# Attention pipeline: one extra trip of lag for the sliding-window blocks across PE, ACT and DVE, with the DVE work reordered in that half

A Trainium2 kernel in raw Bass, reviewed for correctness before it was run.

## The reference

~~~python
import jax, jax.numpy as jnp
from jax import lax
import numpy as np
D_MODEL = 1024
BATCH = 1
SEQ = 512
DEPTH = 2
N_META = 16
BLOCK = 128
WINDOW = 128
ROPE_THETA = 10000.0
EPS = 1e-6
NEG = -1e30
SWA_HEADS = 8
SWA_KV_HEADS = 2
SWA_HEAD_DIM = 64
SWA_GROUP = SWA_HEADS // SWA_KV_HEADS
MLA_HEADS = 8
MLA_Q_RANK = 256
MLA_KV_RANK = 128
MLA_NOPE_DIM = 64
MLA_ROPE_DIM = 32
MLA_V_DIM = 64
MLA_QK_DIM = MLA_NOPE_DIM + MLA_ROPE_DIM
SWA_Q_W = SWA_HEADS * SWA_HEAD_DIM
SWA_KV_W = SWA_KV_HEADS * SWA_HEAD_DIM
MLA_OUT_W = MLA_HEADS * MLA_V_DIM
MIX_W = SWA_Q_W + MLA_OUT_W
IN_W = SWA_Q_W + 2 * SWA_KV_W + MLA_Q_RANK + MLA_KV_RANK + MLA_ROPE_DIM
D_FF = -(-8 * D_MODEL // (3 * 256)) * 256
kernel_name = "hymba_swa_sink_mla_hybrid"
def rmsnorm(x, g):
    xf = x.astype(jnp.float32)
    y = xf * lax.rsqrt(jnp.mean(xf * xf, axis=-1, keepdims=True) + EPS)
    return (y * g.astype(jnp.float32)).astype(x.dtype)
def rope(x, pos):
    d = x.shape[-1]
    inv = ROPE_THETA ** (-jnp.arange(0, d, 2, dtype=jnp.float32) / d)
    ang = pos[:, None] * inv[None, :]
    cos = jnp.cos(ang)[:, None, :]
    sin = jnp.sin(ang)[:, None, :]
    xf = x.astype(jnp.float32)
    x1, x2 = xf[..., : d // 2], xf[..., d // 2:]
    return jnp.concatenate([x1 * cos - x2 * sin, x2 * cos + x1 * sin], -1).astype(x.dtype)
def swa_sink_attention(q, k, v, sinks, key_valid):
    B, T, _, D = q.shape
    nb = T // BLOCK
    qb = q.reshape(B, nb, BLOCK, SWA_KV_HEADS, SWA_GROUP, D)
    kb = k.reshape(B, nb, BLOCK, SWA_KV_HEADS, D)
    vb = v.reshape(B, nb, BLOCK, SWA_KV_HEADS, D)
    prev = lambda a: jnp.concatenate([jnp.zeros_like(a[:, :1]), a[:, :-1]], axis=1)
    kw = jnp.concatenate([prev(kb), kb], axis=2)
    vw = jnp.concatenate([prev(vb), vb], axis=2)
    s = jnp.einsum("bnqhgd,bnkhd->bhgnqk", qb, kw,
                   preferred_element_type=jnp.float32) * (D ** -0.5)
    qpos = jnp.arange(T).reshape(nb, BLOCK)
    kpos = jnp.concatenate([qpos - BLOCK, qpos], axis=1)
    kv_ok = key_valid.reshape(nb, BLOCK)
    kv_ok = jnp.concatenate(
        [jnp.concatenate([jnp.zeros((1, BLOCK), bool), kv_ok[:-1]], 0), kv_ok], 1)
    diff = qpos[:, :, None] - kpos[:, None, :]
    mask = (diff >= 0) & (diff < WINDOW) & kv_ok[:, None, :]
    s = jnp.where(mask, s, NEG)
    sink = jnp.broadcast_to(
        sinks.astype(jnp.float32).reshape(SWA_KV_HEADS, SWA_GROUP)[None, :, :, None, None, None],
        s.shape[:-1] + (1,))
    p = jax.nn.softmax(jnp.concatenate([s, sink], axis=-1), axis=-1)[..., :-1]
    o = jnp.einsum("bhgnqk,bnkhd->bnqhgd", p.astype(v.dtype), vw)
    return o.reshape(B, T, SWA_HEADS * D)
def causal_block_attention(q, k, v, key_valid):
    B, T, H, dqk = q.shape
    nb = T // BLOCK
    scale = dqk ** -0.5
    qb = jnp.moveaxis(q.reshape(B, nb, BLOCK, H, dqk), 1, 0)
    kpos = jnp.arange(T)
    def one_block(args):
        qblk, i = args
        s = jnp.einsum("bqhd,bkhd->bhqk", qblk, k,
                       preferred_element_type=jnp.float32) * scale
        qpos = i * BLOCK + jnp.arange(BLOCK)
        mask = (kpos[None, :] <= qpos[:, None]) & key_valid[None, :]
        p = jax.nn.softmax(jnp.where(mask, s, NEG), axis=-1)
        return jnp.einsum("bhqk,bkhd->bqhd", p.astype(v.dtype), v)
    o = lax.map(one_block, (qb, jnp.arange(nb)))
    return jnp.moveaxis(o, 0, 1).reshape(B, T, H * v.shape[-1])
def setup_inputs(seed: int = 0) -> dict:
    key = jax.random.key(seed)
    ks = jax.random.split(key, 20)
    f32 = jnp.float32
    nrm = lambda k, shape, scale: jax.random.normal(k, shape, f32) * scale
    gain = lambda k, shape: 1.0 + 0.02 * jax.random.normal(k, shape, f32)
    return {
        "x": nrm(ks[0], (BATCH, SEQ, D_MODEL), 1.0),
        "meta_tokens": nrm(ks[1], (N_META, D_MODEL), 1.0),
        "attn_norm": gain(ks[2], (DEPTH, D_MODEL)),
        "w_in": nrm(ks[3], (DEPTH, D_MODEL, IN_W), D_MODEL ** -0.5),
        "q_norm": gain(ks[4], (DEPTH, MLA_Q_RANK)),
        "w_q_up": nrm(ks[5], (DEPTH, MLA_Q_RANK, MLA_HEADS * MLA_QK_DIM), MLA_Q_RANK ** -0.5),
        "kv_norm": gain(ks[6], (DEPTH, MLA_KV_RANK)),
        "w_kv_up": nrm(ks[7], (DEPTH, MLA_KV_RANK, MLA_HEADS * (MLA_NOPE_DIM + MLA_V_DIM)),
                        MLA_KV_RANK ** -0.5),
        "sinks": nrm(ks[8], (DEPTH, SWA_HEADS), 1.0),
        "out_norm_swa": gain(ks[9], (DEPTH, SWA_Q_W)),
        "out_norm_mla": gain(ks[10], (DEPTH, MLA_OUT_W)),
        "w_o": nrm(ks[11], (DEPTH, MIX_W, D_MODEL), MIX_W ** -0.5),
        "ffn_norm": gain(ks[12], (DEPTH, D_MODEL)),
        "w_gate": nrm(ks[13], (DEPTH, D_MODEL, D_FF), D_MODEL ** -0.5),
        "w_up": nrm(ks[14], (DEPTH, D_MODEL, D_FF), D_MODEL ** -0.5),
        "w_down": nrm(ks[15], (DEPTH, D_FF, D_MODEL), D_FF ** -0.5),
        "final_norm": gain(ks[16], (D_MODEL,)),
    }
def reference(x, meta_tokens, attn_norm, w_in, q_norm, w_q_up, kv_norm, w_kv_up, sinks,
              out_norm_swa, out_norm_mla, w_o, ffn_norm, w_gate, w_up, w_down, final_norm):
    B, S, D = x.shape
    front = (-N_META) % BLOCK
    back = (-S) % BLOCK
    T = front + N_META + S + back
    h = jnp.concatenate([
        jnp.zeros((B, front, D), x.dtype),
        jnp.broadcast_to(meta_tokens.astype(x.dtype)[None], (B, N_META, D)),
        x,
        jnp.zeros((B, back, D), x.dtype)], axis=1)
    idx = jnp.arange(T)
    key_valid = (idx >= front) & (idx < front + N_META + S)
    pos = (idx - front).astype(jnp.float32)
    o1 = SWA_Q_W
    o2 = o1 + SWA_KV_W
    o3 = o2 + SWA_KV_W
    o4 = o3 + MLA_Q_RANK
    o5 = o4 + MLA_KV_RANK
    for l in range(DEPTH):
        u = rmsnorm(h, attn_norm[l])
        proj = u @ w_in[l]
        q_a = rope(proj[..., :o1].reshape(B, T, SWA_HEADS, SWA_HEAD_DIM), pos)
        k_a = rope(proj[..., o1:o2].reshape(B, T, SWA_KV_HEADS, SWA_HEAD_DIM), pos)
        v_a = proj[..., o2:o3].reshape(B, T, SWA_KV_HEADS, SWA_HEAD_DIM)
        out_a = swa_sink_attention(q_a, k_a, v_a, sinks[l], key_valid)
        q_b = (rmsnorm(proj[..., o3:o4], q_norm[l]) @ w_q_up[l]).reshape(
            B, T, MLA_HEADS, MLA_QK_DIM)
        kv_b = (rmsnorm(proj[..., o4:o5], kv_norm[l]) @ w_kv_up[l]).reshape(
            B, T, MLA_HEADS, MLA_NOPE_DIM + MLA_V_DIM)
        k_rope = rope(proj[..., o5:][:, :, None, :], pos)
        q_full = jnp.concatenate(
            [q_b[..., :MLA_NOPE_DIM], rope(q_b[..., MLA_NOPE_DIM:], pos)], axis=-1)
        k_full = jnp.concatenate(
            [kv_b[..., :MLA_NOPE_DIM],
             jnp.broadcast_to(k_rope, (B, T, MLA_HEADS, MLA_ROPE_DIM))], axis=-1)
        v_b = kv_b[..., MLA_NOPE_DIM:]
        out_b = causal_block_attention(q_full, k_full, v_b, key_valid)
        mix = jnp.concatenate([rmsnorm(out_a, out_norm_swa[l]),
                               rmsnorm(out_b, out_norm_mla[l])], axis=-1)
        h = h + mix @ w_o[l]
        u = rmsnorm(h, ffn_norm[l])
        h = h + (jax.nn.silu(u @ w_gate[l]) * (u @ w_up[l])) @ w_down[l]
    h = rmsnorm(h, final_norm)
    start = front + N_META
    return h[:, start:start + S]
_drawn_inputs = setup_inputs
def setup_inputs(seed=0):
    import zlib
    import numpy as np
    out = dict(_drawn_inputs(seed))
    spreads = {}
    factors = {'q_norm': 5.653,
     'kv_norm': 2.779,
     'sinks': 3.827,
     'out_norm_swa': 3.731,
     'out_norm_mla': 3.743,
     'ffn_norm': 4.056,
     'final_norm': 2.84}
    for name, (base, spread) in spreads.items():
        noise = np.random.default_rng([zlib.crc32(name.encode()), seed]).standard_normal(out[name].shape)
        drawn = base * np.exp(spread * noise) if base else spread * noise
        out[name] = __import__('jax').numpy.asarray(drawn.astype(out[name].dtype))
    for name, factor in factors.items():
        out[name] = (out[name] * factor).astype(out[name].dtype)
    return out
~~~

## The kernel before

This version passed the check below.

Parts that the change does not touch are left out, as marked.

~~~python
from contextlib import ExitStack
import numpy as np
import concourse.bass as bass
from concourse import mybir
F32 = mybir.dt.float32
F32R = mybir.dt.float32r
ALU = mybir.AluOpType
ACT = mybir.ActivationFunctionType
AX = mybir.AxisListType
P = 128
D_MODEL = 1024
DEPTH = 2
N_META = 16
SEQ = 512
T = N_META + SEQ
NB = SEQ // P
EPS = 1e-6
NEG = -1e30
HEADS = 8
SWA_DIM = 64
Q_RANK = 256
KV_RANK = 128
NOPE = 64
ROPE = 32
V_DIM = 64
SWA_SCALE = SWA_DIM ** -0.5
MLA_SCALE = (NOPE + ROPE) ** -0.5
D_FF = -(-8 * D_MODEL // (3 * 256)) * 256
KT = D_MODEL // P
FT = D_FF // P
UNIT = KT * P
CHUNK = T // 2
U_IN, U_KV, U_Q, U_O, U_GU, U_DOWN = 0, 10, 11, 13, 21, 21 + 2 * FT
DOWN_PARTS = (6, 6, 5, 5)
DOWN_AT = (0, 6, 12, 17)
UNITS = U_DOWN + KT * len(DOWN_PARTS)
RAW, SPLIT = 4, 2
O_UNITS = [(0, 0), (2, 0), (0, 1), (2, 1), (4, 0), (6, 0), (4, 1), (6, 1)]
S_RING, PT_BANK, O_BANK = 4, 5, 7
S_LONG = 512 - (T - P)
STAT_AT, ROOT_AT, MIX_AT = 42, 47, 49
META_AT, META_BANK = (1, 14), 4
PROJ = ["kva", "S1", "kr", "qa0", "qa1", "Skv", "KRS", "ka", "Sq", "q0", "q1", "q2", "q3", "va",
        "n0", "n1", "n2", "n3", "VA", "V0", "V1", "VM", "H0", "H1", "H2", "H3", "H4", "H5", "H6", "H7"]
ACT_DRAIN = ["n0", "n1", "n2", "n3"]
DRAIN = ["S1", "kva"] + [name for name in PROJ[2:] if name not in ACT_DRAIN]
UNIT_OF = {"kva": 0, "kr": 1, "qa0": 2, "qa1": 3, "ka": 4, "q0": 5, "q1": 6, "q2": 7, "q3": 8, "va": 9}
A_G = len(PROJ)
A_O = A_G + 2
A_F = A_O + KT
A_D = A_F + 2 * FT + 1
ACCS = A_D + KT
STAT_TILES = [KT, 1, 2, 4, 4, KT]
ST_ATTN, ST_KV, ST_Q, ST_SWA, ST_MLA, ST_FFN = range(6)
STATS = len(STAT_TILES)
C_ID, C_ONES, C_SEL, C_MASK, C_COS, C_SIN, C_TBL = 0, 128, 256, 320, 576, 576 + T, 576 + 2 * T
C_END = 576 + 3 * T
G_ATTN, G_FFN, G_Q, G_KV, G_SWA, G_MLA, G_SINK, G_LAYER = 0, 8, 16, 18, 19, 23, 27, 35
G_FINAL = DEPTH * G_LAYER
def build(nc, xT, consts, gains, w_in, w_kv, w_q, w_o, w_gate, w_up, w_down, out):
    ctx = ExitStack()
    with ctx:
# ... lines 63 to 70 left out
        def sem(name):
            return ctx.enter_context(nc.semaphore(name))
# ... lines 73 to 142 left out
        ps = ctx.enter_context(nc.psum_tensor("ps", [P, 8, 512], F32))
# ... lines 144 to 202 left out
            if L == DEPTH:
                return acc0(DEPTH)
            return acc0(L) + (PROJ.index(names[k]) if k in names else A_G + k - ST_SWA if k < ST_FFN else A_F + 1)
        def wait_sum_read(eng, L, k):
            if stat(L, k):
                eng.wait_ge(acc_ready, (stat_acc(L, k - 1) if k else stat_acc(L - 1, STATS - 1)) + 1)
        def wait_used(eng, n, it=0):
            L, r = divmod(n, UNITS)
            if r >= U_DOWN:
                m, x = divmod(r - U_DOWN, 4)
                if x < 3:
                    eng.wait_ge(unit_used, it * 3 + (3 * (KT * L + m) + x + 1))
                else:
                    eng.wait_ge(acc_ready, it + (acc0(L) + A_D + m + 1))
                return
            if r >= U_GU:
                j = r - U_GU
                a = A_F + (j + 1 if j else 0)
            elif r >= U_O:
                m0, half = O_UNITS[r - U_O]
                if not half:
                    eng.wait_ge(o_half_used, 4 * L + sum(1 - y for _, y in O_UNITS[:r - U_O]) + 1)
                    return
                a = A_O + m0 + 1
            else:
                a = PROJ.index({U_KV: "VM", U_Q: "H3", U_Q + 1: "H7"}.get(r) or
                               next(k for k, u in UNIT_OF.items() if u == r))
            eng.wait_ge(acc_ready, it * 4 + (acc0(L) + a + 1))
        def first(L):
            return 0 if L < DEPTH - 1 else N_META
        def chunks(L):
            return [(0, CHUNK), (CHUNK, CHUNK)] if L < DEPTH - 1 else [(N_META, SEQ)]
        def acc_view(slot, L, lo=0, hi=P):
            if slot == "pT":
                return ps[lo:hi, PT_BANK:PT_BANK + 2, 0:CHUNK] if L < DEPTH - 1 else ps[lo:hi, PT_BANK, 0:SEQ]
            if L < DEPTH - 1:
                return ps[lo:hi, 2 * slot:2 * slot + 2, 0:CHUNK]
            return ps[lo:hi, 2 * slot, 0:SEQ]
        def tok_view(tile, L):
            if L < DEPTH - 1:
                return tile.rearrange("p (c n) -> p c n", c=2)
            return tile[:, N_META:T]
        def f32(ap):
            return ap.bitcast(F32)
        def drain_rank(name):
            return DRAIN.index(name) + 1
        def attn_blocks():
            for g in range(2):
                for p in range(4):
                    for half in range(2):
                        head = p + 4 * half if g == 0 else 2 * p + half
                        for b in range(NB):
                            yield g, head, b, p, half
        BLOCKS = list(attn_blocks())
        GB = len(BLOCKS) // 2
        def key_range(g, b):
            diag = N_META + P * b
            if g == 0 and b:
                return diag - P, 2 * P, [b - 1, b], False
            return 0, diag + P, list(range(b + 1)), True
        def s_view(g, b, n):
            if g and b == NB - 1:
                return ps[:, 3:5, :].rearrange("p c n -> p (c n)")[:, S_LONG:S_LONG + n]
            return ps[:, b, 0:n]
        def turned(U, x, w=1):
            g, _, b, _, _ = BLOCKS[U % len(BLOCKS)]
            if g and b == NB - 1:
                return ps[:, 4:6, :].rearrange("p c n -> p (c n)")[:, 512 - P + P * x:512 - P + P * (x + w)]
            return ps[:, PT_BANK + 1 - U % 2, P * x:P * (x + w)]
        def pieces(g, b):
            _, _, blocks, meta = key_range(g, b)
            return [0] * meta + [N_META * meta + P * x for x in range(len(blocks))]
        def mix_tile(part, t):
            if t < 4:
                return (mix_hi_a if part == "hi" else mix_lo_a)[:, t, :]
            return (mix_hi_b if part == "hi" else mix_lo_b)[:, t - 4, :]
        def mix_part(dve, L, t, f):
            dve.wait_ge(mixh_ready, L * KT + t + 1)
            dve.tensor_tensor(mix_tile("lo", t)[:, f:], oT[:, t, f:], f32(mix_tile("hi", t)[:, f:]), ALU.subtract)\
               .then_inc(mix_ready, 1)
        def ffn_u(dve, u_part, L, m, f):
            g = L * G_LAYER + G_FFN + m
            dve.wait_ge(drained, acc0(L) + A_O + m + 1)
            u_part(m, gn[:, g:g + 1], f, 2 * KT * L + KT + m)
        block = ctx.enter_context(nc.Block())
        @block.sync
        def _(sp):
            def load(n, src, width=UNIT, it=0):
                slot = n % RAW
                if n >= RAW:
                    sp.wait_ge(lo_ready, it * 4 + (n - RAW + 1))
                sp.dma_start(raw[:, slot, 0:width], src).then_inc(raw_landed[slot], 16)
            for k in range(KT):
                if k == 0:
                    sp.dma_start(gn[:, :], gains).then_inc(consts_landed, 16)
                sp.dma_start(h[:, k, :], xT[k]).then_inc(h_landed[k], 16)
                if k in (1, 4):
                    n = 0 if k == 1 else 1
                    load(n, w_in[0, n])
            sp.dma_start(cst[:, :], consts).then_inc(consts_landed, 16)
            for L in range(DEPTH):
                n0 = unit0(L)
                for j in range(2 if L == 0 else 0, 10):
                    load(n0 + j, w_in[L, j])
                load(n0 + U_KV, w_kv[L])
                for j in range(2):
                    load(n0 + U_Q + j, w_q[L, j])
                for j in range(KT):
                    load(n0 + U_O + j, w_o[L, j])
                with sp.Fori(0, FT // 2) as i:
                    for c in range(4):
# ... lines 314 to 323 left out
        def _(pool):
            def sums(L, k):
# ... lines 326 to 329 left out
                for j in range(STAT_TILES[k]):
                    pool.wait_ge(sq_made, made0(L, k) + j + 1)
                    pool.wait_ge(sq_added, a0 + j + 1)
                    src = first_sq[:, j, :] if L == 0 and k == ST_ATTN else sq[:, :]
                    pool.tensor_tensor(sq_sum[:, f:], sq_sum[:, f:], src[:, f:], ALU.add).then_inc(sq_added, 1)
            def product(f, L, par, step=0):
# ... lines 336 to 356 left out
        def _(act):
# ... lines 358 to 369 left out
                act.activation(u_hi[:, m, f:], h[:, m, f:], ACT.Copy, scale=gain).then_inc(uh_ready, 1)
            def root(L, k, dst, f=0):
                act.wait_ge(var_ready, stat(L, k) + 1)
                act.activation(dst[:, f:], var[:, f:], ACT.Sqrt).then_inc(r_ready, 1)
            def latent_squares(L, j, k, jj):
                act.wait_ge(drained, acc0(L) + drain_rank(["kva", "qa0", "qa1"][j]))
                square(c_raw[:, j, :], L, k, jj)
            def latent_hi(L, j):
                act.wait_ge(latent_ready, 3 * L + j + 1)
                act.activation(c_hi[:, j, :], c_raw[:, j, :], ACT.Copy).then_inc(ch_ready, 1)
            def rotary_keys(L, j):
                act.wait_ge(drained, acc0(L) + drain_rank("KRS"))
                act.activation(k_mla[64:P, 2 * j:2 * j + 2, :], kr_sum.unsqueeze(1).broadcast_to([64, 2, T]),
                               ACT.Copy).then_inc(krope_ready, 1)
            def nope(L, j):
                a = PROJ.index(f"n{j}")
                act.wait_ge(acc_ready, acc0(L) + a + 1)
                s = a % 4
                for e in range(2):
                    ins = act.activation(k_mla[0:64, 2 * j + e, :].rearrange("p (c n) -> p c n", c=2),
                                         ps[64 * e:64 * e + 64, 2 * s:2 * s + 2, 0:CHUNK], ACT.Copy)
                ins.then_inc(n_copied, 1)
            def swap(L, name, scale, before):
                a = PROJ.index(name)
                s = a % 4
                act.wait_ge(acc_ready, acc0(L) + a + 1)
                if before:
                    act.wait_ge(drained, acc0(L) + drain_rank(before))
                for qd in range(4):
                    o = 32 * (qd ^ 1)
                    ins = act.activation(swapped[o:o + 32, :].rearrange("p (c n) -> p c n", c=2),
                                         ps[32 * qd:32 * qd + 32, 2 * s:2 * s + 2, 0:CHUNK],
                                         ACT.Copy, scale=scale)
                ins.then_inc(swap_ready, 1)
            def attention(L):
                u0, f = L * len(BLOCKS), first(L)
                def copy_pT(i):
                    g, _, b, _, _ = BLOCKS[i]
                    U = u0 + i
                    w = len(pieces(g, b))
                    act.wait_ge(pT_done, U + 1)
                    if U >= 2:
                        act.wait_ge(pv_done, U - 1)
                    act.activation(pT[:, U % 2, 0:w * P], turned(U, 0, w), ACT.Copy).then_inc(pT_copied, 1)
                def exponential(i):
                    g, _, b, _, _ = BLOCKS[i]
                    U = u0 + i
                    n = key_range(g, b)[1] + (1 if g == 0 else 0)
                    c = U % S_RING
                    act.wait_ge(max_ready, U + 1)
                    if U >= S_RING:
                        act.wait_ge(pT_done, U - S_RING + 1)
                    act.activation(probs[:, c, 0:n], s_view(g, b, n), ACT.Exp, bias=neg_max[:, c:c + 1],
                                   accum_out=row_sum[:, c:c + 1]).then_inc(exp_ready, 1)
                for i in range(len(BLOCKS) + 4):
                    if 3 <= i < len(BLOCKS) + 3:
                        copy_pT(i - 3)
                    if i < len(BLOCKS):
                        exponential(i)
                    for g in range(2 if L < DEPTH - 1 else 0):
                        if i == META_AT[g] + 2:
                            meta_exponential(L, g)
                    if i >= 13 and (i - 13) % 8 == 0:
                        pair_squares(L, (i - 13) // 8)
                    if i == ROOT_AT:
                        root(L, ST_SWA, r_kv, f)
                    if i >= MIX_AT + 1 and (i - MIX_AT - 1) % 2 == 0 and (i - MIX_AT - 1) // 2 < 4:
                        mix_part(L, (i - MIX_AT - 1) // 2)
                pair_squares(L, 7)
            def pair_squares(L, p):
                act.wait_ge(o_copied, L * 8 + p + 1)
                if p % 4 == 0 and L < DEPTH - 1:
                    act.wait_ge(m_dve, 20 * L + 10 * (p // 4 + 1))
                square(oT[:, p, first(L):], L, ST_SWA + p // 4, p % 4, first(L))
            def mix_part(L, t):
                f = first(L)
                act.wait_ge(mixf_ready, L * KT + t + 1)
                act.activation(mix_tile("hi", t)[:, f:], oT[:, t, f:], ACT.Copy).then_inc(mixh_ready, 1)
            def meta_exponential(L, g):
                w = N_META + (1 if g == 0 else 0)
                act.wait_ge(m_dve, 20 * L + 10 * g + 4)
                act.activation(ms[:, :, 0:w], ms[:, :, 0:w], ACT.Exp).then_inc(m_exp, 1)
            hi(0)
            for m in range(KT):
                if m == 0:
                    act.wait_ge(consts_landed, 16)
                act.wait_ge(h_landed[m], 16)
                gained(m, gn[:, G_ATTN + m:G_ATTN + m + 1], 0)
                act.activation(first_sq[:, m, :], h[:, m, :], ACT.Square).then_inc(sq_made, 1)
                if m == 3:
                    hi(1)
            for L in range(DEPTH):
                n0, f = unit0(L), first(L)
                gl = L * G_LAYER
                hi(n0 + 2)
                root(L, ST_ATTN, r_main)
                hi(n0 + 3)
                latent_squares(L, 0, ST_KV, 0)
                hi(n0 + 4)
                latent_squares(L, 1, ST_Q, 0)
                hi(n0 + 5)
                latent_squares(L, 2, ST_Q, 1)
                root(L, ST_KV, r_kv)
                hi(n0 + 6)
                swap(L, "ka", 1.0, None)
                for j in range(4):
                    hi(n0 + 7 + j)
                    swap(L, f"q{j}", SWA_SCALE, "ka" if j == 0 else f"q{j - 1}")
                    if j == 0:
                        root(L, ST_Q, r_q)
                    if j == 2:
                        for c in range(3):
                            latent_hi(L, c)
                    rotary_keys(L, j)
                hi(n0 + 11)
                for j in range(4):
                    nope(L, j)
                hi(n0 + 12)
                hi(n0 + 13)
# ... lines 489 to 527 left out
                def down(m, step=0, at_m=None, last=False):
                    at_m = m if at_m is None else at_m
                    for c in range(4):
                        n = n0 + U_DOWN + 4 * m + 2 + c
                        if last and c >= 2:
                            if L == DEPTH - 1:
                                continue
# ... lines 535 to 549 left out
        def _(dve):
# ... lines 551 to 638 left out
                dve.tensor_reduce(mrow[:, 1, :], ms[:, :, 0:w], AX.X, ALU.add).then_inc(m_dve, 1)
                dve.wait_ge(m_dve, n0 + 5)
                dve.reciprocal(mrow[:, 2, :], mrow[:, 1, :]).then_inc(m_dve, 1)
                dve.wait_ge(m_dve, n0 + 6)
                dve.tensor_tensor(ms[:, :, 0:N_META], ms[:, :, 0:N_META],
                                  mrow[:, 2, :].unsqueeze(2).broadcast_to([N_META, HEADS, N_META]),
                                  ALU.mult).then_inc(m_dve, 1)
            def meta_turned(L, g):
                dve.wait_ge(m_pe, 3 * (2 * L + g) + 2)
                dve.tensor_copy(mpT[:, :], ps[0:N_META, META_BANK, 256:256 + HEADS * N_META]).then_inc(m_dve, 1)
            def meta_out(L, g):
                dve.wait_ge(m_pe, 3 * (2 * L + g) + 3)
                dve.tensor_copy(oT[:, 4 * g:4 * g + 4, 0:N_META],
                                ps[:, META_BANK, 384:384 + 4 * N_META].rearrange("p (t n) -> p t n", t=4))\
                   .then_inc(m_dve, 2)
            def attention(L):
                u0, f = L * len(BLOCKS), first(L)
                def put_sink(i):
                    g, head, b, _, _ = BLOCKS[i]
                    n = key_range(g, b)[1]
                    col = L * G_LAYER + G_SINK + head
                    dve.wait_ge(s_ready, u0 + i + 1)
                    dve.tensor_copy(ps[:, b, n:n + 1], gn[:, col:col + 1]).then_inc(sink_put, 1)
                def row_max(i):
                    g, head, b, _, _ = BLOCKS[i]
                    U = u0 + i
                    n = key_range(g, b)[1]
                    c = U % S_RING
                    dve.wait_ge(s_ready, U + 1)
                    if g == 0:
                        n += 1
                        dve.wait_ge(sink_put, L * GB + i + 1)
                    if U >= S_RING:
                        dve.wait_ge(exp_ready, U - S_RING + 1)
                    dve.tensor_reduce(neg_max[:, c:c + 1], s_view(g, b, n), AX.X, ALU.max, negate=True)\
                       .then_inc(max_ready, 1)
                def invert(i):
                    U = u0 + i
                    c = U % S_RING
                    dve.wait_ge(exp_ready, U + 1)
                    if U >= S_RING:
                        dve.wait_ge(p_ready, U - S_RING + 1)
                    dve.reciprocal(inv_sum[:, c:c + 1], row_sum[:, c:c + 1]).then_inc(inv_ready, 1)
                def normalise(i):
                    g, _, b, _, _ = BLOCKS[i]
                    U = u0 + i
                    c = U % S_RING
                    dve.wait_ge(inv_ready, U + 1)
                    cols = probs[:, c, 0:key_range(g, b)[1]]
                    dve.tensor_scalar(cols, cols, inv_sum[:, c:c + 1], None, ALU.mult).then_inc(p_ready, 1)
                def copy_o(p):
                    dve.wait_ge(pv_done, u0 + 8 * p + 8)
                    dve.tensor_copy(oT[:, p, N_META:], ps[:, O_BANK, :]).then_inc(o_copied, 1)
                put_sink(0)
                for i in range(len(BLOCKS) + 4):
                    if i >= 12 and (i - 12) % 8 == 0:
                        copy_o((i - 12) // 8)
                    if i < len(BLOCKS):
                        row_max(i)
                    if 1 <= i <= len(BLOCKS):
                        invert(i - 1)
                    if i + 1 < GB:
                        put_sink(i + 1)
                    if 1 <= i <= len(BLOCKS):
                        normalise(i - 1)
                    for g in range(2 if L < DEPTH - 1 else 0):
                        for step, work in ((1, meta_masked), (3, meta_probs), (5, meta_turned), (8, meta_out)):
                            if i == META_AT[g] + step:
                                work(L, g)
                    if i == STAT_AT:
                        mean_square(L, ST_SWA, acc0(L) + A_G, "pT", 4 * P, L, part=0)
                    if STAT_AT < i <= STAT_AT + 4:
                        mean_square(L, ST_SWA, acc0(L) + A_G, "pT", 4 * P, L, part=i - STAT_AT)
                    if i >= MIX_AT and (i - MIX_AT) % 2 == 0 and (i - MIX_AT) // 2 < 4:
                        mix_full(L, (i - MIX_AT) // 2)
                    if i >= MIX_AT + 3 and (i - MIX_AT - 3) % 2 == 0 and (i - MIX_AT - 3) // 2 < 4:
                        mix_part(dve, L, (i - MIX_AT - 3) // 2, f)
                copy_o(7)
            def mix_full(L, t):
                f, g = first(L), t // 4
                gain = gn[:, L * G_LAYER + G_SWA + t:][:, 0:1]
                if t % 4 == 0:
                    dve.wait_ge(r_ready, stat(L, ST_SWA + g) + 1)
                dve.scalar_tensor_tensor(out=oT[:, t, f:], in0=oT[:, t, f:], scalar=gain, in1=(r_kv, r_q)[g][:, f:],
                                         op0=ALU.mult, op1=ALU.mult).then_inc(mixf_ready, 1)
            lo(0)
            dve.wait_ge(consts_landed, 16)
            for m in range(KT):
                dve.wait_ge(h_landed[m], 16)
                u_part(m, gn[:, G_ATTN + m:G_ATTN + m + 1], 0, m)
                if m == 3:
                    lo(1)
            dve.wait_ge(consts_landed, 32)
            dve.tensor_copy(ident_r[:, :], ident).then_inc(masks_ready, 1)
            dve.tensor_copy(mask_r[:, :], cst[:, C_MASK:C_MASK + 2 * P]).then_inc(masks_ready, 1)
            for L in range(DEPTH):
                n0, a0, f = unit0(L), acc0(L), first(L)
                gl = L * G_LAYER
                mean_square(L, ST_ATTN, a0 + PROJ.index("S1"), 1, D_MODEL, 0, a0 + 1)
                lo(n0 + 2)
                dve.wait_ge(r_ready, stat(L, ST_ATTN) + 1)
                scaled(L, "kva", c_raw[:, 0, :], r_main[:, :]).then_inc(drained, 1)
                dve.tensor_tensor(tbl_r[64:P, :], tbl[64:P, :], r_main[64:P, :], ALU.mult).then_inc(tables_ready, 1)
                dve.tensor_tensor(cos_r[:, :], cos_t, r_main[:, :], ALU.mult).then_inc(tables_ready, 1)
                dve.tensor_tensor(sin_r[:, :], sin_t, r_main[:, :], ALU.mult).then_inc(tables_ready, 1)
                dve.wait_ge(tables_ready, 3 * L + 3)
                s = proj_wait(L, "kr")
                dve.tensor_tensor(two(kr_t[0:64, :]), bank(s, 0, 64), two(tbl_r[64:P, :]), ALU.mult)\
                   .then_inc(drained, 1)
                lo(n0 + 3)
                scaled(L, "qa0", c_raw[:, 1, :], r_main[:, :]).then_inc(drained, 1)
                lo(n0 + 4)
                scaled(L, "qa1", c_raw[:, 2, :], r_main[:, :]).then_inc(drained, 1)
                lo(n0 + 5)
                mean_square(L, ST_KV, a0 + PROJ.index("Skv"), PROJ.index("Skv") % 4, KV_RANK, 0)
                s = proj_wait(L, "KRS")
                dve.tensor_copy(two(kr_sum), bank(s, 64, P)).then_inc(drained, 1)
                lo(n0 + 6)
                rotate(L, "ka", k_swa[:, :], 1.0, 0)
                mean_square(L, ST_Q, a0 + PROJ.index("Sq"), PROJ.index("Sq") % 4, Q_RANK, 0)
# ... lines 759 to 778 left out
                for j in range(HEADS):
                    if j == HEADS - 1:
                        dve.wait_ge(n_copied, len(ACT_DRAIN) * (L + 1))
                    s = proj_wait(L, f"H{j}")
                    dve.scalar_tensor_tensor(out=two(q_mla[:, j, :]), in0=bank(s), scalar=MLA_SCALE, in1=two(tbl),
                                             op0=ALU.mult, op1=ALU.mult)\
                       .then_inc(drained, 1 if j < HEADS - 1 else 1 + len(ACT_DRAIN))
                    if j % 4 == 3:
                        lo(n0 + 13 + j // 4)
# ... lines 788 to 842 left out
                def down(m, step=0, it=None, last=False):
                    for c in range(4):
                        n = n0 + U_DOWN + 4 * m + 2 + c
                        if last and c >= 2:
                            if L < DEPTH - 1:
                                lo(n)
# ... lines 849 to 876 left out
        def _(pe):
            def split_products(outs, n, tiles, rhs, begin, end):
                for x, (j, k, m_cols) in enumerate(tiles):
                    wh = w_hi[:, n % SPLIT, j:j + m_cols]
                    wl = w_lo[:, n % SPLIT, j:j + m_cols]
                    for y, (w, r) in enumerate(((wh, rhs[0]), (wh, rhs[1]), (wl, rhs[0]))):
                        for o, (c, cn) in outs:
                            mm = pe.matmul(o, w, (r(k) if callable(r) else r[:, k, :])[:, c:c + cn], start=begin and x == 0 and y == 0,
                                           stop=end and x == len(tiles) - 1 and y == 2)
                return mm
            def acc_outs(slot, L, m_cols=P):
# ... lines 888 to 898 left out
            def project(L):
                n0, a0 = unit0(L), acc0(L)
                for a, name in enumerate(PROJ):
                    slot = a % 4
                    if a >= 4:
                        before = PROJ[:a - 3]
                        pe.wait_ge(drained, a0 + max(drain_rank(x) for x in before if x in DRAIN))
                        if "n0" in before:
                            pe.wait_ge(n_copied, len(ACT_DRAIN) * L + sum(x in ACT_DRAIN for x in before))
                    if name in UNIT_OF:
                        n = n0 + UNIT_OF[name]
# ... lines 910 to 917 left out
                    elif name in ("S1", "Skv", "Sq"):
                        if a == 1 and L == 0:
                            pe.wait_ge(consts_landed, 32)
                        statistics(L, {"S1": ST_ATTN, "Skv": ST_KV, "Sq": ST_Q}[name], slot, 0)
# ... lines 922 to 976 left out
            def meta_scores(L, g):
                if g:
                    pe.wait_ge(m_dve, 20 * L + 10)
                for head in range(HEADS):
                    mm = pe.matmul(ps[0:N_META, META_BANK, 32 * head:32 * head + N_META],
                                   q_rows(g, head, 0, N_META), k_rows(g, head, 0, N_META), start=True, stop=True)
                    if g == 0 and head == HEADS // 2 - 1:
                        mm.then_inc(m_half, 1)
                        pe.wait_ge(m_half, L + 1)
# ... lines 986 to 996 left out
                    p, half = (head % 4, head // 4) if g == 0 else (head // 2, head % 2)
                    c = 384 + N_META * p
                    mm = pe.matmul(ps[64 * half:64 * half + 64, META_BANK, c:c + N_META],
                                   v_rows(g, head, None), mpT[:, N_META * head:N_META * head + N_META],
                                   start=True, stop=True)
                mm.then_inc(m_pe, 1)
            def attention(L):
                u0 = L * len(BLOCKS)
                def scores(i):
                    g, head, b, _, _ = BLOCKS[i]
                    U = u0 + i
                    k0, n, _, _ = key_range(g, b)
                    if i >= S_RING:
                        pe.wait_ge(exp_ready, U - S_RING + 1)
                        if g and b == NB - 1:
                            pe.wait_ge(pT_copied, U - S_RING + 1)
                    q = q_rows(g, head, N_META + P * b, P)
                    if i == GB + NB - 1 and L < DEPTH - 1:
                        pe.wait_ge(m_dve, 20 * L + 20)
                    if g and b == NB - 1:
                        pe.matmul(ps[:, 3, S_LONG:512], q, k_rows(g, head, 0, n - P), start=True, stop=True)
                        pe.matmul(ps[:, 4, 0:P], q, k_rows(g, head, n - P, P), start=True, stop=False)
                        out_, m0 = ps[:, 4, 0:P], P
                    else:
                        pe.matmul(ps[:, b, 0:n], q, k_rows(g, head, k0, n), start=True, stop=False)
                        masked = min(n, 2 * P) if g == 0 else P
                        out_, m0 = ps[:, b, n - masked:n], 2 * P - masked
                    pe.matmul(out_, ident_r[:, :], mask_r[:, m0:2 * P], start=False, stop=True)\
                      .then_inc(s_ready, 1)
                def turn(i):
                    g, _, b, _, _ = BLOCKS[i]
                    U = u0 + i
                    pe.wait_ge(p_ready, U + 1)
                    if i >= 2:
                        pe.wait_ge(pT_copied, U - 1)
                    for x, c in enumerate(pieces(g, b)):
                        mm = pe.transpose(turned(U, x), probs[:, U % S_RING, c:c + P], ident)
                    mm.then_inc(pT_done, 1)
                def outputs(i):
                    g, head, b, p, half = BLOCKS[i]
                    U = u0 + i
                    _, _, blocks, meta = key_range(g, b)
                    pe.wait_ge(pT_copied, U + 1)
                    if i % 8 == 0 and U:
                        pe.wait_ge(o_copied, U // 8)
                    o = ps[64 * half:64 * half + 64, O_BANK, P * b:P * b + P]
                    c0 = P if meta else 0
                    if meta:
                        pe.matmul(o, v_rows(g, head, None), pT[0:N_META, U % 2, 0:P], start=True, stop=False)
                    for x, kb in enumerate(blocks):
                        mm = pe.matmul(o, v_rows(g, head, kb), pT[:, U % 2, c0 + P * x:c0 + P * x + P],
                                       start=x == 0 and not meta, stop=x == len(blocks) - 1)
                    mm.then_inc(pv_done, 1)
                scores(0)
                for i in range(len(BLOCKS) + 4):
                    if 2 <= i < len(BLOCKS) + 2:
                        turn(i - 2)
                    if i + 1 < len(BLOCKS):
                        scores(i + 1)
                    if i >= 4:
                        outputs(i - 4)
                    for g in range(2 if L < DEPTH - 1 else 0):
                        for step, work in ((0, meta_scores), (4, meta_turn), (7, meta_outputs)):
                            if i == META_AT[g] + step:
                                work(L, g)
                    if i == STAT_AT:
                        pe.wait_ge(pT_copied, u0 + STAT_AT - 1)
                        statistics(L, ST_SWA, "pT", L)
                        pe.wait_ge(drained, acc0(L) + A_G + 1)
            for L in range(DEPTH):
                n0, a0 = unit0(L), acc0(L)
                project(L)
                pe.wait_ge(drained, a0 + A_G)
                pe.wait_ge(masks_ready, 2)
                pe.wait_ge(krope_ready, 4 * (L + 1))
                attention(L)
                def unit(n, slot, tiles, rhs, begin, end, step=0):
                    pe.wait_ge(lo_ready, step + (n + 1))
                    split_products(acc_outs(slot, L), n, tiles, rhs, begin, end)\
                        .then_inc(acc_ready if end else unit_used, 1)
                whole = [(k * P, k, P) for k in range(KT)]
                mix = (lambda t: mix_tile("hi", t), lambda t: mix_tile("lo", t))
                pe.wait_ge(mix_ready, L * KT + 4)
                for j, (m0, half) in enumerate(O_UNITS):
                    n = n0 + U_O + j
                    pe.wait_ge(lo_ready, n + 1)
                    for k in range(4):
                        if half:
                            pe.wait_ge(mix_ready, L * KT + 4 + k + 1)
                        for m in (m0, m0 + 1):
                            if not half and k == 0 and m >= 4:
                                pe.wait_ge(drained, a0 + A_O + m - 3)
                            if not half and k == 0 and m == 3:
                                pe.wait_ge(o_copied, 8 * L + 8)
                            mm = split_products(acc_outs(m % 4, L), n,
                                                [((4 * (m - m0) + k) * P, 4 * half + k, P)], mix,
                                                half == 0 and k == 0, half == 1 and k == 3)
                            if half and k == 3:
                                mm.then_inc(acc_ready, 1)
                    if not half:
                        mm.then_inc(o_half_used, 1)
                    if j == 0:
                        statistics(L, ST_MLA, "pT", L)
                        pe.wait_ge(drained, a0 + A_G + 2)
                a1 = a0 + A_F
                for j, i_acc in enumerate((0, 2, 3, 4)):
                    if i_acc < 4:
                        pe.wait_ge(drained, a0 + A_O + 4 + i_acc + 1)
                    if j == 0:
                        pe.wait_ge(lo_ready, n0 + U_GU + 1)
                        for k in range(KT):
                            pe.wait_ge(u_ready, 2 * KT * L + KT + k + 1)
                            mm = split_products(acc_outs(0, L), n0 + U_GU, [whole[k]], (u_hi, u_lo), k == 0,
                                                k == KT - 1)
                        mm.then_inc(acc_ready, 1)
                        pe.wait_ge(drained, a0 + A_O + 4 + 2)
# ... lines 1113 to 1161 left out
def _tiles(w, k_tiles):
    L, K, M = w.shape
# ... lines 1164 to 1170 left out
def kernel(x, meta_tokens, attn_norm, w_in, q_norm, w_q_up, kv_norm, w_kv_up, sinks,
# ... lines 1172 to 1200 left out
    args = [nc.dram_tensor(k, a.shape, mybir.dt.from_np(a.dtype), kind="ExternalInput").ap()
            for k, a in arrays.items()]
    args.append(nc.dram_tensor("out_t", (KT, P, SEQ), F32, kind="ExternalOutput").ap())
# ... lines 1204 to 1207 left out
~~~

## The change

The attention loop software-pipelines 64 blocks over three engines. The sliding-window half has an additional sink write on DVE. A helper `due(i, lag)` gives blocks of that half one more trip before each later stage (invert and normalise, transpose, copy of P^T, output product, copy-out, squares), while the MLA half keeps its old lags. On DVE the invert of an older block now comes before the row maximum and its normalise after it, so dependent small operations have other work between them. At the seam between the halves, each stage handles two blocks in one trip to return to the shorter lag.

~~~diff
--- before.py
+++ after.py
@@ -254,8 +254,11 @@
                         for b in range(NB):
                             yield g, head, b, p, half
         BLOCKS = list(attn_blocks())
         GB = len(BLOCKS) // 2
+        def due(i, lag):
+            return [x for x in (i - lag - 1, i - lag)
+                    if 0 <= x < len(BLOCKS) and i == x + lag + (x < GB)]
         def key_range(g, b):
             diag = N_META + P * b
             if g == 0 and b:
                 return diag - P, 2 * P, [b - 1, b], False
@@ -421,17 +424,18 @@
                         act.wait_ge(pT_done, U - S_RING + 1)
                     act.activation(probs[:, c, 0:n], s_view(g, b, n), ACT.Exp, bias=neg_max[:, c:c + 1],
                                    accum_out=row_sum[:, c:c + 1]).then_inc(exp_ready, 1)
                 for i in range(len(BLOCKS) + 4):
-                    if 3 <= i < len(BLOCKS) + 3:
-                        copy_pT(i - 3)
+                    for x in due(i, 3):
+                        copy_pT(x)
                     if i < len(BLOCKS):
                         exponential(i)
                     for g in range(2 if L < DEPTH - 1 else 0):
                         if i == META_AT[g] + 2:
                             meta_exponential(L, g)
-                    if i >= 13 and (i - 13) % 8 == 0:
-                        pair_squares(L, (i - 13) // 8)
+                    for x in due(i, 6):
+                        if x % 8 == 7:
+                            pair_squares(L, x // 8)
                     if i == ROOT_AT:
                         root(L, ST_SWA, r_kv, f)
                     if i >= MIX_AT + 1 and (i - MIX_AT - 1) % 2 == 0 and (i - MIX_AT - 1) // 2 < 4:
                         mix_part(L, (i - MIX_AT - 1) // 2)
@@ -690,18 +694,25 @@
                     dve.wait_ge(pv_done, u0 + 8 * p + 8)
                     dve.tensor_copy(oT[:, p, N_META:], ps[:, O_BANK, :]).then_inc(o_copied, 1)
                 put_sink(0)
                 for i in range(len(BLOCKS) + 4):
-                    if i >= 12 and (i - 12) % 8 == 0:
-                        copy_o((i - 12) // 8)
-                    if i < len(BLOCKS):
+                    for x in due(i, 5):
+                        if x % 8 == 7:
+                            copy_o(x // 8)
+                    if i <= GB:
+                        for x in due(i, 1):
+                            invert(x)
                         row_max(i)
-                    if 1 <= i <= len(BLOCKS):
-                        invert(i - 1)
-                    if i + 1 < GB:
-                        put_sink(i + 1)
-                    if 1 <= i <= len(BLOCKS):
-                        normalise(i - 1)
+                        for x in due(i, 1):
+                            normalise(x)
+                        if i + 1 < GB:
+                            put_sink(i + 1)
+                    else:
+                        if i < len(BLOCKS):
+                            row_max(i)
+                        for x in due(i, 1):
+                            invert(x)
+                            normalise(x)
                     for g in range(2 if L < DEPTH - 1 else 0):
                         for step, work in ((1, meta_masked), (3, meta_probs), (5, meta_turned), (8, meta_out)):
                             if i == META_AT[g] + step:
                                 work(L, g)
@@ -1048,14 +1059,14 @@
                                        start=x == 0 and not meta, stop=x == len(blocks) - 1)
                     mm.then_inc(pv_done, 1)
                 scores(0)
                 for i in range(len(BLOCKS) + 4):
-                    if 2 <= i < len(BLOCKS) + 2:
-                        turn(i - 2)
+                    for x in due(i, 2):
+                        turn(x)
                     if i + 1 < len(BLOCKS):
                         scores(i + 1)
-                    if i >= 4:
-                        outputs(i - 4)
+                    for x in due(i, 4):
+                        outputs(x)
                     for g in range(2 if L < DEPTH - 1 else 0):
                         for step, work in ((0, meta_scores), (4, meta_turn), (7, meta_outputs)):
                             if i == META_AT[g] + step:
                                 work(L, g)
~~~

## The check

The check is the build for the chip, then a run in the instruction-level simulator with its race detector on. The run must end, and the outputs must be finite and agree with the reference within bounds. The ways it can end:

A. it passes
B. a data race: two accesses to the same memory (SBUF, PSUM or DRAM) that nothing orders, a PSUM bank conflict among them
C. a semaphore race: a wait that different increments can meet, or an increment or clear that is not ordered with a wait and can change what the wait sees
D. deadlock or hang: instructions wait on each other for ever, whether the build finds the cycle, the simulator stops, or the run times out
E. NaN or inf turns up in an output or on the way
F. wrong values: finite, but they differ from the reference by more than the check allows
G. a read of memory that was never written or still holds another tile's data, or an access out of bounds
H. the build refuses the kernel: no space, an operand or instruction that the hardware rules do not allow, or a check of the builder such as low-precision accumulation
I. the chip stops the program with an error

## The review, before the run

**Schedule.** `BLOCKS` has 64 entries and `GB` is 32. `due(i, lag)` runs x < 32 at trip x+lag+1 and x ≥ 32 at trip x+lag. Each block appears once, and blocks 31 and 32 share trip 32+lag. The last output is x = 63 at trip 67, inside `range(68)`. `copy_o(7)` and `pair_squares(L, 7)` would fall at trips 68 and 69, so only the explicit tail calls run them. Increment totals are unchanged.

**Steady state of group 0.**
- At trip i, DVE runs `invert(i-2)`, `row_max(i)`, `normalise(i-2)`, `put_sink(i+1)`. The invert needs exp(i-2), which needs turn(i-6) from PE trip i-3. This is safe.
- PE runs `turn(i-3)`, `scores(i+1)`, `outputs(i-5)`. The scores need exp(i-3), which depends on nothing later.
- ACT runs `copy_pT(i-4)`, needing turn(i-4) and outputs(i-6), both in PE trip i-1. This is safe.
- `outputs(8q)` at trip 8q+5 needs `copy_o(q-1)`, at the start of DVE trip 8q+5, which needs outputs(8q-1) from PE trip 8q+4. This is safe.

**Buffers.**
- `probs`, `row_sum`, `neg_max` and `inv_sum` are rings of four. `pT_done`, `exp_ready` and `p_ready` still guard them by block number, independent of trip.
- The `pT` pair is guarded by `act.wait_ge(pv_done, U - 1)`. The transpose banks 5 and 6 are guarded by `pe.wait_ge(pT_copied, U - 1)`.
- The sink write waits for `s_ready`, and the row maximum waits for `sink_put`.
- No ordering was dropped, so a data race is unlikely. Arithmetic and shapes are untouched.

**Meta work.** It sits at trips 1 to 9 and 14 to 22. Its `m_dve`, `m_exp` and `m_pe` order still resolves, because each stage needs only earlier trips of the other engines.

**Seam, the place deserving least trust.** A long MLA block (g = 1, b = 3) spreads its scores over banks 3 and 4, and its transposes use banks 4 and 5. `scores` therefore has an extra wait: `if g and b == NB - 1: pe.wait_ge(pT_copied, U - S_RING + 1)`. The first such block is 35, which `scores(i + 1)` issues at PE trip 34. With u0 = 0 the wait is `pT_copied >= 32`, so `copy_pT(31)` must have finished.

PE trip 34 in program order:
1. `due(34, 2)` gives [31, 32], so `turn(31)` and `turn(32)` run. The latter needs copy(30), which needs outputs(28) from trip 33. Both complete.
2. `scores(35)` waits for `pT_copied >= 32`.
3. `due(34, 4)` gives [29], so `outputs(29)` comes after `scores(35)`.

On ACT, `due(35, 3)` gives [31, 32], so `copy_pT(31)` opens trip 35. Its waits are `pT_done >= 32`, met by turn(31), and `pv_done >= 30`. The second needs outputs 0 to 29. PE has issued only outputs 0 to 28 when it stops, so `pv_done` stands at 29.

The cycle is closed: `scores(35)` waits for copy(31), copy(31) waits for outputs(29), and outputs(29) stands behind `scores(35)` in PE's stream. PE does not step past a blocked wait. In the shown code `outputs` is the only incrementer of `pv_done`, and `copy_pT` the only one of `pT_copied`. DVE soon runs out of scores as well.

The old schedule did not have this cycle. `outputs(29)` ran at PE trip 33, one trip ahead of `scores(35)`. Later long blocks stay safe under lag 4: `scores(39)` at trip 38 needs copy(35), which needs outputs(33) from trip 37. Only the first long block follows blocks with the longer lag.

Nothing in layer 0 before this point looks able to fail first. Issuing `outputs(29)` before `scores(35)` in that trip, or letting group 0's outputs catch up one trip earlier, would break the cycle.

Chances: A 3%, B 2%, C 1%, D 92%, E 0.5%, F 0.5%, G 0.5%, H 0.5%, I 0%.

Forecast: D.

## The result

The version deadlocked.

~~~text
DeadlockException: Deadlock detected!
simulate(): machine quiescent with 6 timeline(s) still parked — deadlock:
  core 0 I-149: parked on SemWait { wait: SyncWait { sync_type: semaphore, id: 114, ant_name: Some("lo_ready"), wait_mode: sem_ge_imm, wait_value: Some(16), wait_reg: None }, receive_overhead_ns: 0 }
  core 0 I-2725: parked on SemWait { wait: SyncWait { sync_type: semaphore, id: 134, ant_name: Some("s_ready"), wait_mode: sem_ge_imm, wait_value: Some(36), wait_reg: None }, receive_overhead_ns: 11 }
  core 0 I-425: parked on SemWait { wait: SyncWait { sync_type: semaphore, id: 122, ant_name: Some("sq_made"), wait_mode: sem_ge_imm, wait_value: Some(15), wait_reg: None }, receive_overhead_ns: 8 }
  core 0 I-5477: parked on SemWait { wait: SyncWait { sync_type: semaphore, id: 141, ant_name: Some("pT_copied"), wait_mode: sem_ge_imm, wait_value: Some(32), wait_reg: None }, receive_overhead_ns: 12 }
  core 0 I-964: parked on SemWait { wait: SyncWait { sync_type: semaphore, id: 142, ant_name: Some("pv_done"), wait_mode: sem_ge_imm, wait_value: Some(30), wait_reg: None }, receive_overhead_ns: 8 }
  core 0 I-966: parked on DeviceAcquire { device: Engine { engine: Activation, component: WAIT_STAGE }, role: OTHER, parts: DeviceParts { mask: 65535, mode: 0 } }
  Core 0: PE waits for ACT, ACT waits for PE.
  The program has branches, so an instruction said to be still to come may never run.
  Core 0: PE is stuck at I-5477 (EventSemaphore, just before kernel.py:1028): pT_copied (Sem141) is 31 and must be >= 32. ACT I-964 (Activation, kernel.py:416) would add 1, but ACT is stuck at it; 96 more instructions would add to it.
  Core 0: ACT is stuck at I-964 (Activation, kernel.py:416): pv_done (Sem142) is 29 and must be >= 30. PE I-5483 (Matmult, kernel.py:1058) would add 1, but comes 5 instructions after I-5477, where PE is stuck; 98 more instructions would add to it.
  Core 0: DVE is stuck at I-2725 (EventSemaphore, just before kernel.py:677): s_ready (Sem134) is 35 and must be >= 36. PE I-5480 (Matmult, kernel.py:1035) would add 1, but comes 3 instructions after I-5477, where PE is stuck; 92 more instructions would add to it.
  Core 0: SP is stuck at I-149 (DMACopy, kernel.py:297): lo_ready (Sem114) is 15 and must be >= 16. DVE I-3001 (TensorTensor, kernel.py:557) would add 1, but comes 170 instructions after I-2725, where DVE is stuck; 90 more instructions would add to it.
[cut]
~~~

## The repair

A later version passed the same check. Against the failing version:

~~~diff
--- before.py
+++ after.py
@@ -1013,19 +1013,19 @@
                 mm.then_inc(m_pe, 1)
             def attention(L):
                 u0 = L * len(BLOCKS)
                 def scores(i):
                     g, head, b, _, _ = BLOCKS[i]
                     U = u0 + i
                     k0, n, _, _ = key_range(g, b)
                     if i >= S_RING:
                         pe.wait_ge(exp_ready, U - S_RING + 1)
-                        if g and b == NB - 1:
+                        if g and b == NB - 1 and i >= GB + S_RING:
                             pe.wait_ge(pT_copied, U - S_RING + 1)
                     q = q_rows(g, head, N_META + P * b, P)
                     if i == GB + NB - 1 and L < DEPTH - 1:
                         pe.wait_ge(m_dve, 20 * L + 20)
                     if g and b == NB - 1:
                         pe.matmul(ps[:, 3, S_LONG:512], q, k_rows(g, head, 0, n - P), start=True, stop=True)
                         pe.matmul(ps[:, 4, 0:P], q, k_rows(g, head, n - P, P), start=True, stop=False)
                         out_, m0 = ps[:, 4, 0:P], P
                     else:
~~~

## Why

**The fault.** Two unchanged waits and one moved call close a cycle between PE and ACT. The cycle lies where the two halves of the block list meet, at `GB` = 32.

The unchanged wait in `scores` is:

`if g and b == NB - 1: pe.wait_ge(pT_copied, U - S_RING + 1)`

The first block it applies to is 35 (g = 1, b = 3). With `u0` = 0 it asks for `pT_copied` >= 32, so `copy_pT(31)` must have finished. The unchanged wait in `copy_pT` is `act.wait_ge(pv_done, U - 1)`. For block 31 it asks for `pv_done` >= 30, so `outputs(29)` must have finished.

The moved call is `for x in due(i, 4): outputs(x)`. Block 29 is below `GB`, so it now runs at trip 34. Under `outputs(i - 4)` it ran at trip 33.

**Code order on PE.** Trip 34 runs `turn(31)` and `turn(32)`, then `scores(35)`, then `outputs(29)`.

- The waiter is `scores(35)`, and it stands first.
- `outputs(29)`, which must release the chain, stands behind it in the same stream.
- On ACT, `copy_pT(31)` opens trip 35, the result of `due(35, 3)`.

So `scores(35)` waits for `copy_pT(31)`, which waits for `outputs(29)`, which cannot be reached.

**The message fits.** PE sees `pT_copied` at 31 and needs 32. ACT sees `pv_done` at 29 and needs 30. `s_ready` is 35, so `scores(0)` to `scores(34)` are complete and the next is `scores(35)`.

The message places the missing `pv_done` increment 5 instructions after the blocked wait. That matches the three matmuls of `scores(35)` plus the two of `outputs(29)`, since block 29 has b = 1, two key blocks and no meta piece. The values below 64 place the stop in layer 0.

DVE is parked on `s_ready` >= 36, which is `row_max(35)`. SP's `lo_ready` wait depends on DVE, as the message says. Both are consequences.

**The repair.** It adds `and i >= GB + S_RING` to the condition, so block 35 skips the `pT_copied` wait. Every other long block keeps it.

This is a cure, because the wait protects nothing at block 35:

- Its scores use bank 3 and columns 0 to 127 of bank 4.
- Four blocks earlier, a long MLA block would have put its first transpose in bank 4, columns 384 to 511, and ACT would read it there. That is the hazard for blocks 39, 43 and so on.
- Block 31 is in the first half, with g = 0 and U odd. Its transposes lie only in bank 5 (`PT_BANK + 1 - U % 2`).

The other claims on those banks stay guarded. Block 31's scores in bank 3 are released by `pe.wait_ge(exp_ready, U - S_RING + 1)`. The meta work in bank 4 is released by `pe.wait_ge(m_dve, 20 * L + 20)`. The condition tests `i`, not `U`, so it covers both layers. The repaired version passed with the race detector on.

**Not involved.** The repair leaves the new DVE order, the sink order and every `due` call in place. The later `copy_pT` trip is not needed for the cycle: one trip earlier, `copy_pT(31)` would still wait for `outputs(29)`. With `outputs(29)` still at trip 33, ACT would be released (both by argument, not run).

**Not settled.** No run shows whether the new schedule is faster. The message as shown does not name the engine parked on `sq_made`; the only wait on it in the printed code is Pool's.

## On a chip

The chip would hang as well, because the code's waits cannot be satisfied in any timing and the run would end in an execution timeout. The Trainium skill's TensorE page says matmuls start and complete in program order and only weight loads are pulled ahead, so `outputs(29)` could not overtake the blocked `scores(35)`; its page on debugging hangs lists unsatisfiable semaphore waits as a cause of hangs. No chip run is shown.

## The review in hindsight

The review forecast D and named the exact cycle, with the values the tool later printed: `pT_copied` short of 32, and `pv_done` at 29 where 30 is needed. The deciding step was to list PE's trip 34 in program order and place `scores(35)` before `outputs(29)`, then follow `copy_pT(31)` back to `outputs(29)`. It also rightly cleared the later long blocks, by checking that `scores(39)` needs only `outputs(33)` from trip 37.

One gap remains, in the remedy. The review explained the extra wait by the long blocks' shared banks ("`scores` therefore has an extra wait") and did not ask whether block 35 needs it. It proposed moving `outputs(29)` forward or letting group 0 catch up a trip earlier, neither of which was run.

Working out `turned(31, ...)` would have shown that block 31 transposes only into bank 5, while block 35's scores touch banks 3 and 4. The wait was superfluous for that one block, and dropping it there is the change that passed.

## What to carry to other kernels

When a pipeline's lag changes for only part of its blocks, write out each engine's program order at the seam and follow every wait there back to the instruction that satisfies it. Look for a producer that now stands behind a waiter in the same engine's stream, especially for waits that apply only to some blocks. Then ask which bytes or banks the wait protects: if the block it looks back to does not use them, dropping it there is a candidate repair. Check first that no other access to those bytes or banks relies on the same wait, and run the result with a race detector.
